# A change to a kernel

A Trainium2 kernel in raw Bass for eight cores. Each change is traced through the code before it is run; then its result is given, and at the end why.

## The inputs

From the reference program:

~~~python
D_MODEL = 1024
BATCH = 4
SEQ = 4096
DEPTH = 1
MEM_LEN = 256
EPS = 1e-6
CONV_WIDTH = CONV_HEADS = None
CONV_K = 3
CONV_GROUPS = 8
CONV_DIM = D_MODEL
GM_HEADS = 8
GM_HEAD_DIM = D_MODEL // GM_HEADS
GM_DIM = GM_HEADS * GM_HEAD_DIM
CHUNK = 128
MIX_DIM = CONV_DIM + GM_DIM
IN_DIM = 4 * CONV_DIM + 3 * GM_DIM
X_HEADS = 4
X_HEAD_DIM = D_MODEL // X_HEADS
kernel_name = "hybrid_shortconv_gmlp_memxattn_block"
def setup_inputs(seed: int = 0) -> dict:
    key = jax.random.key(seed)
    ks = jax.random.split(key, 20)
    f32 = jnp.float32
    L = DEPTH
    nrm = lambda k, shape, scale: jax.random.normal(k, shape, f32) * scale
    return {
        "x": nrm(ks[0], (BATCH, SEQ, D_MODEL), 1.0),
        "mem": nrm(ks[1], (BATCH, MEM_LEN, D_MODEL), 1.0),
        "norm_mix_g": 1.0 + nrm(ks[2], (L, D_MODEL), 0.02),
        "w_in": nrm(ks[3], (L, D_MODEL, IN_DIM), D_MODEL ** -0.5),
        "conv_w": nrm(ks[4], (L, CONV_K, CONV_DIM), CONV_K ** -0.5),
        "gm_ln_g": 1.0 + nrm(ks[5], (L, GM_DIM), 0.02),
        "gm_ln_b": nrm(ks[6], (L, GM_DIM), 0.02),
        "gm_ws": nrm(ks[7], (L, GM_HEADS, CHUNK, CHUNK), 0.5 * CHUNK ** -0.5),
        "gm_bs": 1.0 + nrm(ks[8], (L, GM_HEADS, CHUNK), 0.02),
        "w_out": nrm(ks[9], (L, MIX_DIM, D_MODEL), MIX_DIM ** -0.5),
        "norm_x_g": 1.0 + nrm(ks[10], (L, D_MODEL), 0.02),
        "norm_mem_g": 1.0 + nrm(ks[11], (L, D_MODEL), 0.02),
        "w_q": nrm(ks[12], (L, D_MODEL, D_MODEL), D_MODEL ** -0.5),
        "w_kv": nrm(ks[13], (L, D_MODEL, 2 * D_MODEL), D_MODEL ** -0.5),
        "w_xo": nrm(ks[14], (L, D_MODEL, D_MODEL), D_MODEL ** -0.5),
        "norm_final_g": 1.0 + nrm(ks[15], (D_MODEL,), 0.02),
    }
~~~

## The kernel

This version passes the check below. Parts that the changes do not touch are left out, as marked.

~~~python
import numpy as np
from contextlib import ExitStack
import concourse.bass as bass
import concourse.mybir as mybir
from concourse.bass_utils import run_bass_kernel_spmd
F32 = mybir.dt.float32
BF16 = mybir.dt.bfloat16
AF = mybir.ActivationFunctionType
ALU = mybir.AluOpType
EPS = 1e-6
NCORES = 8
TOK = 2048
NT = 16
D = 1024
NSLOT = 7
PF = 3
NXS = 13
STAGE = list(range(5, 16)) + [1, 2]
NX1 = 4
NS2 = 3
REGB = 35200
W_EL = 8192
class Arena:
    def __init__(self, base_ap, nelem):
        self.base = base_ap
        self.n = nelem
        self.off = 0
    def alloc(self, free_shape, dtype):
        n = int(np.prod(free_shape))
        nb = n * (2 if dtype == F32 else 1)
        nb = (nb + 15) // 16 * 16
        assert self.off + nb <= self.n, ("arena overflow", self.off, nb, self.n)
        ap = self.base[:, self.off:self.off + nb]
        self.off += nb
        if dtype == F32:
            ap = ap.bitcast(F32)
        ap = ap[:, 0:n]
        if len(free_shape) == 2:
            ap = ap.rearrange("p (a b) -> p a b", a=free_shape[0])
        elif len(free_shape) == 3:
            ap = ap.rearrange("p (a b c) -> p a b c", a=free_shape[0], b=free_shape[1])
        elif len(free_shape) == 4:
            ap = ap.rearrange("p (a b c d) -> p a b c d", a=free_shape[0], b=free_shape[1], c=free_shape[2])
        return ap
GROUPS = [(kind, j, tg) for tg in range(2) for j in range(2) for kind in ("gc", "xa")]
GROUPS += [(kind, 2, tg) for tg in range(2) for kind in ("gc", "xa")]
GROUPS += [(kind, j, tg) for tg in (2, 3) for j in range(3) for kind in ("gc", "xa")]
GROUPS += [(kind, j, tg) for j in range(3) for tg in range(4) for kind in ("za", "gb")]
for _j in range(3, 8):
    if _j == 4:
        GROUPS += [(kind, c, 0) for kind in ("k", "vt") for c in range(8)]
    GROUPS += [(kind, _j, tg) for tg in range(4) for kind in ("gc", "xa")]
    GROUPS += [(kind, _j, tg) for tg in range(4) for kind in ("za", "gb")]
FOLD = [("M", k, hp) for k in range(8) for hp in range(2)] + [("O", c, cg) for c in range(8) for cg in range(2)]
def zb_groups(j):
    return [g for tg in range(4) for g in (("zb", j, tg), FOLD[4 * j + tg])]
def v_groups(i):
    return [("v", i, tt) for tt in range(4)]
def u_groups(i):
    return [("u", 4 * (i // 4) + hh, i % 4) for hh in range(4)]
for _j in range(7):
    GROUPS += zb_groups(_j)
GROUPS += v_groups(0) + zb_groups(7) + v_groups(1)
for _i in range(6):
    GROUPS += u_groups(_i) + v_groups(_i + 2)
GROUPS += u_groups(6) + u_groups(7)
GNO = {g: n for n, g in enumerate(GROUPS)}
KNO = {}
for _k in ("gc", "xa", "za", "gb", "zb", "v", "u", "k", "vt", "M", "O"):
    for _n, _g in enumerate([g for g in GROUPS if g[0] == _k]):
        KNO[_g] = _n + 1
BLOCKS = [(kind, j) for j in range(3) for kind in ("gc", "xa")]
BLOCKS += [(kind, j) for j in range(3) for kind in ("za", "gb")]
for _j in range(3, 8):
    BLOCKS += [("gc", _j), ("xa", _j), ("za", _j), ("gb", _j)]
BLOCKS += [("zb", j) for j in range(8)]
BLOCKS += [("u", j) for j in range(8)]
BNO = {b: n for n, b in enumerate(BLOCKS)}
COL = {"gb": 0, "gc": 1024, "xa": 2048, "za": 3072, "u": 4096, "zb": 5120}
NORM = list(range(16)) + [17, 18]
NPOS = {i: n + 1 for n, i in enumerate(NORM)}
ON_ACT = [1, 2, 5, 9, 13]
ON_DVE = [i for i in NORM if i not in ON_ACT]
def build_program():
    nc = bass.Bass("TRN2", target_bir_lowering=False)
    def din(name, shape):
        return nc.dram_tensor(name, list(shape), F32, kind="ExternalInput").ap()
    x_d = din("x", [TOK, D])
    xh_d = din("xh", [128, 16])
    mem_d = din("mem", [256, D])
    w_in_d = din("w_in", [48 * 128, D])
    w_v_d = din("w_v", [D, D])
    w_out_d = din("w_out", [2048, D])
    w_qt_d = din("w_qt", [D, D])
    w_kv_d = din("w_kv", [D, 2048])
    w_xo_d = din("w_xo", [D, D])
# ... lines 97 to 108 left out
    out_d = nc.dram_tensor("out", [TOK, D], F32, kind="ExternalOutput").ap()
# ... lines 110 to 114 left out
    with ExitStack() as es:
        def sb(name, shape, dt):
            return es.enter_context(nc.sbuf_tensor("sb_" + name, list(shape), dt))
        def sem(name):
            return es.enter_context(nc.semaphore("s_" + name))
        regA = sb("regA", [128, 16400], BF16)
        mixT = sb("mixT", [128, 16, 2048], BF16)
        wout = sb("wout", [128, 16, 1024], BF16)
        kT = sb("kT", [128, 8, 256], BF16)
# ... lines 124 to 131 left out
        mhalf = sb("mhalf", [128, 4], F32)
        regB = sb("regB", [128, REGB], BF16)
        psf = [es.enter_context(nc.psum_tensor("ps%d" % b, [128, 512], F32)) for b in range(8)]
        psT = {b: psf[b][:, :].bitcast(BF16) for b in range(4, 8)}
        hT = regA[:, 0:16400].rearrange("p (k n) -> p k n", k=8)
        wkv = wout[:, :, :].rearrange("p j n -> p (j n)").rearrange("p (k n) -> p k n", k=8)
        wqt = wout[:, 0:8, :]
        wxo = wout[:, 8:16, :]
        wv = [wout[:, 4 * cg:4 * cg + 4, :].rearrange("p j n -> p (j n)").rearrange("p (k n) -> p k n", k=8)
              for cg in range(2)]
        vo = regB[:, 0:W_EL].rearrange("p (k n) -> p k n", k=8)
        ar = Arena(regB, REGB)
        ybuf = ar.alloc([2, 2050], BF16)
        gcs = ar.alloc([2, 512], BF16)
        gch = ar.alloc([16], BF16)
        ccv = ar.alloc([2, 512], BF16)
        gbc = ar.alloc([2, 512], BF16)
        gbs = ar.alloc([2, 512], BF16)
        mT = ar.alloc([8, 256], BF16)
        assert ar.off >= W_EL, ar.off
        x1_off = ar.off
        hn = ar.alloc([4, 1024], BF16)
        sqj = ar.alloc([2, 1024], BF16)
        gmixb = ar.alloc([1024], F32)
        wsb = ar.alloc([8, 128], BF16)
        trilb = ar.alloc([128], BF16)
        late_end = ar.off
        wblk = ar.alloc([NSLOT, 8, 128], BF16)
        gv0 = ar.alloc([4, 512], BF16)
        nmr = ar.alloc([2, 16], F32)
        spt = ar.alloc([2, 512], BF16)
        gub = ar.alloc([2, 512], BF16)
        stt = ar.alloc([2, 16, 6], F32)
        mvv = ar.alloc([2, 16, 2], F32)
        rs4 = ar.alloc([2, 16], F32)
        tm4 = ar.alloc([2, 16], F32)
        ngm = ar.alloc([2, 16], F32)
        epsb = ar.alloc([1], F32)
        gmix8 = ar.alloc([8], F32)
        xh = ar.alloc([8, 2], F32)
        sqh = ar.alloc([8, 2], F32)
        xhg = ar.alloc([8, 2], F32)
        hsum = ar.alloc([2], F32)
        hroot = ar.alloc([2], F32)
        hrs = ar.alloc([2], F32)
        ss = ar.alloc([19], F32)
        rs = ar.alloc([19], F32)
        tms = ar.alloc([19], F32)
        Rb = ar.alloc([8, 128], F32)
        WcT = ar.alloc([8, 128], BF16)
        gv = [gv0, kT[:, :, :].rearrange("p c m -> p (c m)").rearrange("p (a b) -> p a b", a=4)]
        grow = Rb.rearrange("p h s -> p (h s)")
        ident32 = WcT.rearrange("p h t -> p (h t)").bitcast(F32)[:, 0:128]
        ones32 = wsb.rearrange("p h s -> p (h s)").bitcast(F32)[:, 0:128]
        ar.off = x1_off
        km = ar.alloc([8, 1024], BF16)
        assert ar.off <= late_end, (ar.off, late_end)
        ar = Arena(regA, 16400)
        x1 = ar.alloc([NX1, 1024], F32)
        gfin = ar.alloc([1024], F32)
        x1b = ar.alloc([2, 1024], BF16)
        x1T = ar.alloc([2, 8, 128], BF16)
        sq2 = ar.alloc([1024], BF16)
        ar = Arena(regB, late_end + NSLOT * 1024)
        ar.off = late_end
        Pb = ar.alloc([2, 1024], BF16)
        PT = ar.alloc([2, 8, 128], BF16)
        ssa = ar.alloc([NS2], F32)
        ssb = ar.alloc([NS2], F32)
        tma = ar.alloc([NS2], F32)
        tmb = ar.alloc([NS2], F32)
        rsa = ar.alloc([NS2], F32)
        rsb = ar.alloc([NS2], F32)
        smx = ar.alloc([2, 4], F32)
        nmx = ar.alloc([2, 4], F32)
        den = ar.alloc([2, 4], F32)
        rden = ar.alloc([2, 4], F32)
        def xst(i):
            return mixT[:, STAGE[i % NXS if i < 16 else i - 14], :].bitcast(F32)
        def yrow(j):
            if j == 2:
                return mixT[:, 3:5, :].rearrange("p j n -> p (j n)")[:, 0:2050]
            return ybuf[:, j % 2, :]
        def haloat(j):
            return 4 * j if j < 3 else 0
        def tbank(i):
            return psT[4 + i % 4]
        def dst_of(i):
            if i < 16:
                return hT, 2 + i * 128, 0, 128
            return mT, (i - 17) * 128, 0, 128
        s_ident, s_grow, s_gmem, s_gx = sem("ident"), sem("grow"), sem("gmem"), sem("gx")
        s_convw, s_lng, s_lnb, s_bsb = sem("convw"), sem("lng"), sem("lnb"), sem("bsb")
        s_wsb, s_tril, s_gfin = sem("wsb"), sem("tril"), sem("gfin")
        s_x = {i: sem("x%d" % i) for i in NORM}
        s_wb = [sem("wb%d" % n) for n in range(NSLOT)]
        s_wkv = [sem("wkv%d" % n) for n in range(4)]
        s_wout = [sem("wout%d" % n) for n in range(4)]
        s_wqt, s_wxo = sem("wqt"), sem("wxo")
        s_wv = [sem("wv%d" % n) for n in range(2)]
        s_x1 = [sem("x1_%d" % n) for n in range(NX1)]
        s_st = [sem("st%d" % n) for n in range(NX1)]
        s_xh, s_gmix8 = sem("xh"), sem("gmix8")
        s_const, s_idb, s_gp, s_gmixb = sem("const"), sem("idb"), sem("gp"), sem("gmixb")
        s_sd, s_rsm = sem("sd"), sem("rsm")
        s_hq, s_hs, s_hm, s_hd = sem("hq"), sem("hs"), sem("hm"), sem("hd")
        s_hr, s_hg, s_hh = sem("hr"), sem("hg"), sem("hh")
        s_sq, s_tms, s_rs, s_hn, s_T = sem("sq"), sem("tms"), sem("rs"), sem("hn"), sem("T")
        s_hTa, s_hTd = sem("hTa"), sem("hTd")
        s_mm = sem("mm")
        s_of = {k: sem("ev_" + k) for k in ("gc", "xa", "za", "gb", "zb", "v", "u", "k", "vt", "M", "O")}
        s_halo, s_gch, s_yh = sem("halo"), sem("gch"), sem("yh")
        s_cv, s_gbc, s_a = sem("cv"), sem("gbc"), sem("a")
        s_wsm, s_wsT, s_wct, s_wsum, s_rb = sem("wsm"), sem("wsT"), sem("wct"), sem("wsum"), sem("rb")
        s_st4, s_mv, s_t4, s_r4, s_p4, s_n4 = sem("st4"), sem("mv"), sem("t4"), sem("r4"), sem("p4"), sem("n4")
        s_ab, s_sp, s_spt, s_bu, s_b = sem("ab"), sem("sp"), sem("spt"), sem("bu"), sem("b")
        s_s1, s_xa1, s_sqa, s_tma, s_rsa = sem("s1"), sem("xa1"), sem("sqa"), sem("tma"), sem("rsa")
        s_xb, s_nT, s_tb, s_sc, s_mx, s_nb = sem("xb"), sem("nT"), sem("tb"), sem("sc"), sem("mx"), sem("nb")
        s_E, s_rd, s_P, s_PT, s_pt, s_xo = sem("E"), sem("rd"), sem("P"), sem("PT"), sem("pt"), sem("xo")
        s_dx, s_dp = [sem("dx0"), sem("dx1")], [sem("dp0"), sem("dp1")]
        s_xa2, s_sqb, s_tmb, s_rsb, s_fin = sem("xa2"), sem("sqb"), sem("tmb"), sem("rsb"), sem("fin")
        def back_of(i):
            return (s_hTa, ON_ACT.index(i) + 1) if i in ON_ACT else (s_hTd, ON_DVE.index(i) + 1)
        def n_act(upto):
            return len([i for i in ON_ACT if i in upto])
        def n_dve(upto):
            return len([i for i in ON_DVE if i in upto])
        def ringno(j, tg):
            return 4 * j + tg
        def pairno(j, tg):
            return KNO["gc", j, tg] - 1
        def haloes(j):
            return max(1, j - 1)
        def head(m):
            return 4 * (m // 16) + m % 4, m // 4 % 4
        S1B, SCB, OUTB, XTB, PTB = (6, 7), (0, 1), (2, 3), 4, 5
        SPB = (3, 4, 5)
        def pe_transpose(e, i):
            e.wait_ge(s_hn, NPOS[i])
            before = [t for t in NORM[:NPOS[i] - 1] if t % 4 == i % 4]
            if before:
                gone, val = back_of(before[-1])
                e.wait_ge(gone, val)
            pT = tbank(i)
            for kc in range(8):
                ins = e.transpose(out=pT[:, kc * 128:(kc + 1) * 128], in_=hn[:, i % 4, kc * 128:(kc + 1) * 128],
                                  identity=ident[:])
            ins.then_inc(s_T, 1)
        def pe_bank(e, g):
            n = GNO[g]
            if n >= 3:
                was = GROUPS[n - 3]
                e.wait_ge(s_of[was[0]], KNO[was])
            return psf[n % 3]
        def pe_group(e, kind, j, tg):
            bi = BNO[kind, j]
            slot = bi % NSLOT
            if tg == 0:
                e.wait_ge(s_wb[slot], 16 * (bi // NSLOT + 1))
            ps = pe_bank(e, (kind, j, tg))
            for k in range(8):
                ins = e.matmul(out=ps[:, :], lhsT=wblk[:, slot, k, :], rhs=hT[:, k, 2 + tg * 512:2 + (tg + 1) * 512],
                               start=(k == 0), stop=(k == 7))
            ins.then_inc(s_mm, 1)
        def pe_piece(e, kind, j, tg, tt):
            bi = BNO[kind, j]
            slot = bi % NSLOT
            if tt == 0:
                if tg == 0:
                    e.wait_ge(s_wb[slot], 16 * (bi // NSLOT + 1))
                pe_bank(e, (kind, j, tg))
            there, val = back_of(4 * tg + tt)
            e.wait_ge(there, val)
            ps = psf[GNO[kind, j, tg] % 3]
            lo = 2 + (4 * tg + tt) * 128
            for k in range(8):
                ins = e.matmul(out=ps[:, tt * 128:(tt + 1) * 128], lhsT=wblk[:, slot, k, :], rhs=hT[:, k, lo:lo + 128],
                               start=(k == 0), stop=(k == 7))
            if tt == 3:
                ins.then_inc(s_mm, 1)
        def pe_hsum(e):
            e.wait_ge(s_const, 4)
            e.wait_ge(s_hs, 1)
            e.matmul(out=psf[3][:, 16:18], lhsT=ones32, rhs=hsum[:], start=True, stop=True).then_inc(s_hm, 1)
        def pe_halo(e, j):
            if j == 0:
                e.wait_ge(s_hh, 1)
            if j >= 3:
                e.wait_ge(s_gch, haloes(j - 1))
            c = haloat(j)
            for kind, off in (("gc", c), ("xa", c + 2)):
                slot = BNO[kind, j] % NSLOT
                for k in range(8):
                    ins = e.matmul(out=psf[3][:, off:off + 2], lhsT=wblk[:, slot, k, :], rhs=hT[:, k, 0:2],
                                   start=(k == 0), stop=(k == 7))
            if j >= 2:
                ins.then_inc(s_halo, 1)
        def pe_kv(e):
            e.wait_ge(s_hTd, len(ON_DVE))
            for n in range(16):
                kind, c = ("k", n) if n < 8 else ("vt", n - 8)
                if n % 4 == 0:
                    e.wait_ge(s_wkv[n // 4], 16)
                ps = pe_bank(e, (kind, c, 0))
                for k in range(8):
                    ins = e.matmul(out=ps[:, 0:256], lhsT=wkv[:, k, n * 128:(n + 1) * 128], rhs=mT[:, k, :],
                                   start=(k == 0), stop=(k == 7))
                ins.then_inc(s_mm, 1)
        def pe_fold(e, g):
            kind, a, b = g
            ps = pe_bank(e, g)
            if kind == "M":
                if (a, b) == (0, 0):
                    e.wait_ge(s_wqt, 16)
                    e.wait_ge(s_of["k"], 8)
                for hh in range(2):
                    h = 2 * b + hh
                    for kk in range(2):
                        ins = e.matmul(out=ps[:, hh * 256:(hh + 1) * 256], lhsT=wqt[:, 2 * h + kk, a * 128:(a + 1) * 128],
                                       rhs=kT[:, 2 * h + kk, :], start=(kk == 0), stop=(kk == 1))
            else:
                if (a, b) == (0, 0):
                    e.wait_ge(s_wxo, 16)
                    e.wait_ge(s_of["vt"], 8)
                h, mt = divmod(a, 2)
                for kk in range(2):
                    ins = e.matmul(out=ps[:, :], lhsT=vT[:, 2 * h + kk, mt * 128:(mt + 1) * 128],
                                   rhs=wxo[:, 2 * h + kk, b * 512:(b + 1) * 512], start=(kk == 0), stop=(kk == 1))
            ins.then_inc(s_mm, 1)
        def pe_v(e, i):
            cg, tg = divmod(i, 4)
            if tg == 0:
                e.wait_ge(s_wv[cg], 16)
            for tt in range(4):
                ps = pe_bank(e, ("v", i, tt))
                lo = 2 + (4 * tg + tt) * 128
                for k in range(8):
                    ins = e.matmul(out=ps[:, :], lhsT=hT[:, k, lo:lo + 128], rhs=wv[cg][:, k, :],
                                   start=(k == 0), stop=(k == 7))
                ins.then_inc(s_mm, 1)
        def pe_sp(e, m):
            i, hh = divmod(m, 4)
            j, tg = head(m)
            e.wait_ge(s_ab, 16 * i + 12 + hh + 1)
            if m == 0:
                e.wait_ge(s_rb, 8)
            if m >= 3:
                e.wait_ge(s_spt, m - 2)
            for ck in range(4):
                ins = e.matmul(out=psf[SPB[m % 3]][:, ck * 128:(ck + 1) * 128],
                               lhsT=gv[i % 2][:, ck, hh * 128:(hh + 1) * 128], rhs=WcT[:, j, :], start=True, stop=True)
            ins.then_inc(s_sp, 1)
        def pe_s1(e, t, cg):
            if t >= 1:
                e.wait_ge(s_xa1, 2 * (t - 1) + cg + 1)
            if t % 4 == 0 and cg == 0:
                e.wait_ge(s_b, 4 * (4 + t // 4) + 4)
            for n, jc in enumerate((8, 9, 10, 11, 12, 13, 14, 15, 0, 1, 2, 3, 4, 5, 6, 7)):
                if t == 0 and cg == 0 and jc % 4 == 0:
                    e.wait_ge(s_wout[jc // 4], 16)
                ins = e.matmul(out=psf[S1B[cg]][:, :], lhsT=mixT[:, jc, t * 128:(t + 1) * 128],
                               rhs=wout[:, jc, cg * 512:(cg + 1) * 512], start=(n == 0), stop=(n == 15))
            ins.then_inc(s_s1, 1)
        def pe_xT(e, t):
            e.wait_ge(s_xb, t + 1)
            e.wait_ge(s_spt, 32)
            for kc in range(8):
                ins = e.transpose(out=psT[4][:, kc * 128:(kc + 1) * 128], in_=x1b[:, t % 2, kc * 128:(kc + 1) * 128],
                                  identity=ident[:])
            ins.then_inc(s_nT, 1)
        def pe_scores(e, t, b):
# ... lines 403 to 406 left out
            if t == 0:
                e.wait_ge(s_of["u"], 32)
                e.wait_ge(s_of["v"], 32)
            else:
                e.wait_ge(s_E, 4 * (t - 1) + 2 * b + 2)
            for k in range(8):
# ... lines 413 to 415 left out
        def pe_PT(e, t):
            e.wait_ge(s_P, 4 * t + 4)
            if t == 15:
                e.wait_ge(s_pt, 1)
            for c in range(8):
                ins = e.transpose(out=psT[5][:, c * 128:(c + 1) * 128], in_=Pb[:, t % 2, c * 128:(c + 1) * 128],
                                  identity=ident[:])
            ins.then_inc(s_PT, 1)
        def pe_out(e, t, cg):
            if cg == 0 and t < 14:
                e.wait_ge(s_dp[t % 2], 16 * (t // 2 + 1))
            if cg == 0 and t >= 14:
                e.wait_ge(s_pt, t - 13)
            if t >= 1:
                e.wait_ge(s_xa2, 2 * (t - 1) + cg + 1)
            for c in range(8):
                ins = e.matmul(out=psf[OUTB[cg]][:, :], lhsT=PT[:, t % 2, c, :], rhs=vo[:, c, cg * 512:(cg + 1) * 512],
                               start=(c == 0), stop=(c == 7))
            ins.then_inc(s_xo, 1)
# ... lines 435 to 579 left out
        def act_square(e, i):
            n = NPOS[i]
            e.wait_ge(s_x[i], 16)
            if n >= 3:
                e.wait_ge(s_sq, n - 1)
            e.activation(out=sqj[:, n % 2, :], in_=xst(i), func=AF.Square,
                         accum_out=ss[:, n - 1:n]).then_inc(s_sq, 1)
            if i < 16:
                e.wait_ge(s_sq, n + 1)
                e.activation(out=tms[:, n - 1:n], in_=ss[:, n - 1:n], func=AF.Sqrt, scale=1.0 / D,
                             bias=epsb[:, :]).then_inc(s_sd, 1)
        def act_hsquare(e):
            e.wait_ge(s_xh, 16)
            e.activation(out=sqh, in_=xh, func=AF.Square).then_inc(s_hq, 1)
        def act_hroot(e):
            e.wait_ge(s_hm, 1)
            e.activation(out=hroot[:], in_=psf[3][:, 16:18], func=AF.Sqrt, scale=1.0 / D,
                         bias=epsb[:, :]).then_inc(s_hd, 1)
        def act_back(e, i):
            dst, lo, src, n = dst_of(i)
            e.wait_ge(s_T, NPOS[i])
            pv = tbank(i).rearrange("p (k t) -> p k t", k=8)
            e.activation(out=dst[:, :, lo:lo + n], in_=pv[:, :, src:src + n], func=AF.Copy).then_inc(s_hTa, 1)
        def act_evict(e, g, out, func, width=512):
            n = GNO[g]
            e.wait_ge(s_mm, n + 1)
            e.activation(out=out, in_=psf[n % 3][:, 0:width], func=func).then_inc(s_of[g[0]], 1)
        def act_gc(e, j, tg):
            s = pairno(j, tg)
            if s >= 2:
                e.wait_ge(s_of["xa"], s - 1)
            act_evict(e, ("gc", j, tg), gcs[:, s % 2, :], AF.Copy)
        def act_halo(e, j):
            e.wait_ge(s_halo, haloes(j))
            if j >= 3:
                e.wait_ge(s_yh, j)
            n = 12 if j < 3 else 4
            e.activation(out=gch[:, 0:n], in_=psf[3][:, 0:n], func=AF.Copy).then_inc(s_gch, 1)
        def act_gb(e, j, tg):
            s = ringno(j, tg)
            if s >= 2:
                e.wait_ge(s_gbc, s - 1)
            act_evict(e, ("gb", j, tg), gbs[:, tg % 2, :], AF.Copy)
        def act_v(e, i, tt):
            if i >= 2 and tt == 0:
                e.wait_ge(s_sp, 4 * (i - 2) + 4)
            act_evict(e, ("v", i, tt), gv[i % 2][:, tt, :], AF.Gelu_apprx_tanh)
        def act_u(e, m):
            if m >= 2:
                e.wait_ge(s_bu, m - 1)
            act_evict(e, ("u",) + head(m), gub[:, m % 2, :], AF.Gelu_apprx_tanh)
        def act_norm(e, i, lo, hi):
            for q in range(lo, hi):
                tt, hh = divmod(q, 4)
                if q == lo or q == 8:
                    e.wait_ge(s_n4, 2 * i + q // 8 + 1)
                piece = gv[i % 2][:, tt, hh * 128:(hh + 1) * 128]
                e.activation(out=piece, in_=piece, func=AF.Identity, scale=rs4[:, i % 2, q:q + 1],
                             bias=nmr[:, i % 2, q:q + 1]).then_inc(s_ab, 1)
        def act_sqa(e, t):
            e.wait_ge(s_xa1, 2 * t + 2)
            if t == 15:
                e.wait_ge(s_sqa, t)
            elif t >= 3:
                e.wait_ge(s_sqb, t - 2)
            elif t > 0:
                e.wait_ge(s_sqa, t)
            e.activation(out=sq2, in_=x1[:, t % NX1, :], func=AF.Square,
                         accum_out=ssa[:, t % NS2:t % NS2 + 1]).then_inc(s_sqa, 1)
        def act_sqb(e, t):
            e.wait_ge(s_xa2, 2 * t + 2)
            e.wait_ge(s_sqa, t + 3 if t < 12 else NT)
            if t > 12:
                e.wait_ge(s_sqb, t)
            e.activation(out=sq2, in_=x1[:, t % NX1, :], func=AF.Square,
                         accum_out=ssb[:, t % NS2:t % NS2 + 1]).then_inc(s_sqb, 1)
        def act_exp(e, t):
            for h in range(4):
                if h % 2 == 0:
                    e.wait_ge(s_nb, 2 * t + h // 2 + 1)
                if t >= 2 and h == 0:
                    e.wait_ge(s_dp[t % 2], 16 * (t // 2))
                e.activation(out=Pb[:, t % 2, h * 256:(h + 1) * 256],
                             in_=psf[SCB[h // 2]][:, (h % 2) * 256:(h % 2 + 1) * 256], func=AF.Exp,
                             scale=rsa[:, t % NS2:t % NS2 + 1], bias=nmx[:, t % 2, h:h + 1],
                             accum_out=den[:, t % 2, h:h + 1]).then_inc(s_E, 1)
        def act_PT(e, t):
            e.wait_ge(s_PT, t - 13)
            e.wait_ge(s_xo, 2 * (t - 1))
            e.activation(out=PT[:, t % 2, :, :].rearrange("p c t -> p (c t)"), in_=psT[5][:, :],
                         func=AF.Copy).then_inc(s_pt, 1)
# ... lines 671 to 686 left out
        def act_prog(e):
            e.wait_ge(s_const, 4)
            e.activation(out=sqj[:, 1, 0:1], in_=epsb[:, :], func=AF.Sqrt).then_inc(s_sq, 1)
            e.wait_ge(s_sq, 1)
        def act_main(e):
# ... lines 692 to 724 left out
            for j in range(3):
                act_gc(e, j, 3)
            e.wait_ge(s_hn, n_act(range(16)) + n_dve(range(16)))
            e.wait_ge(s_sq, 17)
            for j in range(3):
                for tg in range(4):
                    act_evict(e, ("za", j, tg), mixT[:, j, tg * 512:(tg + 1) * 512], AF.Silu)
                    act_gb(e, j, tg)
                if j == 0:
                    act_square(e, 17)
                    act_square(e, 18)
            for j in range(3, 8):
# ... lines 737 to 745 left out
                if j == 3:
                    e.wait_ge(s_cv, 36)
                    e.wait_ge(s_hn, len(NORM))
                    e.wait_ge(s_sq, len(NORM) + 1)
                if j == 4:
                    e.wait_ge(s_wsT, 1)
                    e.activation(out=WcT.rearrange("p h t -> p (h t)"), in_=psT[4][:, :], func=AF.Copy).then_inc(s_wct, 1)
                for tg in range(4):
                    act_evict(e, ("za", j, tg), mixT[:, j, tg * 512:(tg + 1) * 512], AF.Silu)
                    act_gb(e, j, tg)
            for j in range(8):
# ... lines 757 to 759 left out
                for tg in range(4):
                    act_evict(e, ("zb", j, tg), mixT[:, 8 + j, tg * 512:(tg + 1) * 512], AF.Silu)
                    if j == 7:
                        act_norm(e, 0, 2 * tg, 2 * tg + 2)
# ... lines 764 to 783 left out
        def dve_hn(e, i):
            n = NPOS[i]
            if n == 1:
                e.wait_ge(s_gmixb, 2)
            before = [t for t in NORM[:n - 1] if t % 4 == i % 4]
            if i < 16:
# ... lines 790 to 792 left out
                if before:
                    e.wait_ge(s_T, NPOS[before[-1]])
                ins = e.scalar_tensor_tensor(out=hn[:, i % 4, :], in0=xst(i), scalar=rs[:, n - 1:n], in1=gmixb,
                                             op0=ALU.mult, op1=ALU.mult)
            else:
                e.wait_ge(s_rsm, i - 16)
                e.wait_ge(s_T, NPOS[before[-1]])
                ins = e.tensor_scalar(out=hn[:, i % 4, :], in0=xst(i), scalar1=rs[:, n - 1:n], scalar2=None, op0=ALU.mult)
            ins.then_inc(s_hn, 1)
        def dve_hsum(e):
            e.wait_ge(s_gmix8, 16)
            e.wait_ge(s_hq, 1)
            e.tensor_tensor(out=xhg, in0=xh, in1=gmix8[:, :].unsqueeze(2).broadcast_to([128, 8, 2]),
                            op=ALU.mult).then_inc(s_hg, 1)
            e.tensor_reduce(out=hsum[:], in_=sqh.rearrange("p k t -> p t k"), op=ALU.add,
                            axis=mybir.AxisListType.X).then_inc(s_hs, 1)
        def dve_hnorm(e):
            e.wait_ge(s_hd, 1)
            e.reciprocal(out=hrs[:], in_=hroot[:]).then_inc(s_hr, 1)
            e.wait_ge(s_hr, 1)
            e.wait_ge(s_hg, 1)
            e.tensor_tensor(out=hT[:, :, 0:2], in0=xhg, in1=hrs[:, :].unsqueeze(1).broadcast_to([128, 8, 2]),
                            op=ALU.mult).then_inc(s_hh, 1)
        def dve_back(e, i):
            dst, lo, src, n = dst_of(i)
            e.wait_ge(s_T, NPOS[i])
            pv = tbank(i).rearrange("p (k t) -> p k t", k=8)
            if i < 16:
                ins = e.tensor_copy(out=dst[:, :, lo:lo + n], in_=pv[:, :, src:src + n])
            else:
                ins = e.tensor_tensor(out=dst[:, :, lo:lo + n], in0=pv[:, :, src:src + n],
                                      in1=gmem[:, :].unsqueeze(2).broadcast_to([128, 8, n]), op=ALU.mult)
            ins.then_inc(s_hTd, 1)
        def dve_y(e, j, tg):
            n = GNO["xa", j, tg]
            s = pairno(j, tg)
            e.wait_ge(s_of["gc"], s + 1)
            e.wait_ge(s_mm, n + 1)
            if j >= 3 and tg == 0:
                e.wait_ge(s_cv, 12 * (j - 1))
            e.tensor_tensor(out=yrow(j)[:, 2 + tg * 512:2 + (tg + 1) * 512], in0=psf[n % 3][:, :],
                            in1=gcs[:, s % 2, :], op=ALU.mult).then_inc(s_of["xa"], 1)
        def dve_yh(e, j):
            e.wait_ge(s_gch, haloes(j))
            c = haloat(j)
            e.tensor_tensor(out=yrow(j)[:, 0:2], in0=gch[:, c:c + 2], in1=gch[:, c + 2:c + 4], op=ALU.mult).then_inc(s_yh, 1)
# ... lines 839 to 860 left out
        def dve_fold(e, g):
# ... lines 862 to 868 left out
            if kind == "M":
                ins = e.tensor_scalar(out=km[:, a, b * 512:(b + 1) * 512], in0=psf[n % 3][:, :], scalar1=gx[:, a:a + 1],
                                      scalar2=None, op0=ALU.mult)
            else:
                ins = e.tensor_copy(out=vo[:, a, b * 512:(b + 1) * 512], in_=psf[n % 3][:, :])
            ins.then_inc(s_of[kind], 1)
        def dve_sp(e, m):
            j, tg = head(m)
            mix = mixT[:, 8 + j, tg * 512:(tg + 1) * 512]
            e.wait_ge(s_sp, m + 1)
            if m >= 2:
# ... lines 880 to 887 left out
        def dve_stats(e, i, tt):
            par = i % 2
            e.wait_ge(s_of["v"], 4 * i + tt + 1)
            if i >= 2 and tt == 0:
                e.wait_ge(s_mv, 16 * (i - 1))
                e.wait_ge(s_n4, 2 * (i - 1))
            for hh in range(4):
                e.bn_stats(out=stt[:, par, 4 * tt + hh, :],
                           in_=gv[par][:, tt, hh * 128:(hh + 1) * 128]).then_inc(s_st4, 1)
            e.wait_ge(s_st4, 16 * i + 4 * tt + 4)
            for hh in range(4):
                e.bn_aggr(out=mvv[:, par, 4 * tt + hh, :], in_=stt[:, par, 4 * tt + hh, :]).then_inc(s_mv, 1)
        def dve_add1(e, t, cg):
            if cg == 0:
                e.wait_ge(s_x1[t % NX1], 16 * (t // NX1 + 1))
            e.wait_ge(s_s1, 2 * t + cg + 1)
            e.tensor_tensor(out=x1[:, t % NX1, cg * 512:(cg + 1) * 512], in0=psf[S1B[cg]][:, :],
                            in1=x1[:, t % NX1, cg * 512:(cg + 1) * 512], op=ALU.add).then_inc(s_xa1, 1)
        def dve_cast(e, t):
            e.wait_ge(s_xa1, 2 * t + 2)
            if t >= 2:
                e.wait_ge(s_dx[t % 2], 16 * (t // 2))
            e.tensor_copy(out=x1b[:, t % 2, :], in_=x1[:, t % NX1, :]).then_inc(s_xb, 1)
        def dve_xT(e, t):
            e.wait_ge(s_nT, 1)
            e.wait_ge(s_sc, 2 * (t - 1))
            e.tensor_copy(out=x1T[:, t % 2, :, :].rearrange("p k t -> p (k t)"), in_=psT[4][:, :]).then_inc(s_tb, 1)
        def dve_max(e, t, b):
            e.wait_ge(s_sc, 2 * t + b + 1)
            e.tensor_reduce(out=smx[:, t % 2, 2 * b:2 * b + 2],
                            in_=psf[SCB[b]][:, :].rearrange("p (h m) -> p h m", h=2), op=ALU.max,
                            axis=mybir.AxisListType.X).then_inc(s_mx, 1)
            e.wait_ge(s_mx, 2 * t + b + 1)
            if b == 0:
                e.wait_ge(s_rsa, t + 1)
            e.tensor_scalar(out=nmx[:, t % 2, 2 * b:2 * b + 2], in0=smx[:, t % 2, 2 * b:2 * b + 2],
                            scalar1=rsa[:, t % NS2:t % NS2 + 1], scalar2=-1.0, op0=ALU.mult,
                            op1=ALU.mult).then_inc(s_nb, 1)
        def dve_share(e, t):
            for b in range(2):
                e.wait_ge(s_E, 4 * t + 2 * b + 2)
                e.reciprocal(out=rden[:, t % 2, 2 * b:2 * b + 2], in_=den[:, t % 2, 2 * b:2 * b + 2]).then_inc(s_rd, 1)
                e.wait_ge(s_rd, 2 * t + b + 1)
                for h in (2 * b, 2 * b + 1):
                    e.tensor_scalar(out=Pb[:, t % 2, h * 256:(h + 1) * 256], in0=Pb[:, t % 2, h * 256:(h + 1) * 256],
                                    scalar1=rden[:, t % 2, h:h + 1], scalar2=None, op0=ALU.mult).then_inc(s_P, 1)
        def dve_add2(e, t, cg):
            e.wait_ge(s_xo, 2 * t + cg + 1)
            e.tensor_tensor(out=x1[:, t % NX1, cg * 512:(cg + 1) * 512], in0=psf[OUTB[cg]][:, :],
                            in1=x1[:, t % NX1, cg * 512:(cg + 1) * 512], op=ALU.add).then_inc(s_xa2, 1)
        def dve_fin(e, t):
            if t == 0:
                e.wait_ge(s_gfin, 16)
            e.wait_ge(s_rsb, t + 1)
            e.scalar_tensor_tensor(out=x1[:, t % NX1, :], in0=x1[:, t % NX1, :], scalar=rsb[:, t % NS2:t % NS2 + 1],
                                   in1=gfin, op0=ALU.mult, op1=ALU.mult).then_inc(s_fin, 1)
# ... lines 944 to 1071 left out
                    for tt in range(4):
                        dve_stats(e, i + 2, tt)
            dve_attention(e)
        def pool_rs(e, i):
            n = NPOS[i]
            e.wait_ge(s_sq, n + 1)
            e.tensor_scalar(out=tms[:, n - 1:n], in0=ss[:, n - 1:n], scalar1=1.0 / D, scalar2=EPS, op0=ALU.mult,
                            op1=ALU.add).then_inc(s_tms, 1)
            e.wait_ge(s_tms, i - 16)
            e.tensor_tensor(out=rs[:, n - 1:n], in0=tms[:, n - 1:n], in1=mhalf[:, 0:1], op=ALU.pow).then_inc(s_rsm, 1)
        def pool_blocks(e, lo, hi):
            for bi in range(lo, min(hi, len(BLOCKS))):
                slot = bi % NSLOT
                if bi >= NSLOT:
                    kind, j = BLOCKS[bi - NSLOT]
                    last = GNO[kind, j, 3] + 1
                    if kind in ("gc", "xa") and j < 3:
                        e.wait_ge(s_halo, 1)
                    e.wait_ge(s_mm, last)
                kind, j = BLOCKS[bi]
                col = COL[kind] + j * 128
                e.dma_start(out=wblk[:, slot, :, :],
                            in_=w_in_d[col:col + 128, :].rearrange("p (k n) -> p k n", k=8)).then_inc(s_wb[slot], 16)
        def pool_mix(e, j, tg):
            s = ringno(j, tg)
            mix = mixT[:, j, tg * 512:(tg + 1) * 512]
            e.wait_ge(s_gbc, s + 1)
            e.wait_ge(s_of["za"], s + 1)
            e.tensor_tensor(out=mix, in0=mix, in1=gbc[:, tg % 2, :], op=ALU.mult).then_inc(s_a, 1)
        def pool_stats(e, i, half):
            par = i % 2
            lo, hi = 8 * half, 8 * half + 8
            e.wait_ge(s_mv, 16 * i + hi)
            if i >= 2:
                e.wait_ge(s_ab, 16 * (i - 2) + hi)
            e.tensor_scalar(out=tm4[:, par, lo:hi], in0=mvv[:, par, lo:hi, 1], scalar1=EPS, scalar2=None,
                            op0=ALU.add).then_inc(s_t4, 1)
            e.tensor_scalar(out=ngm[:, par, lo:hi], in0=mvv[:, par, lo:hi, 0], scalar1=-1.0, scalar2=None,
                            op0=ALU.mult).then_inc(s_p4, 1)
            e.wait_ge(s_t4, 2 * i + half + 1)
            e.tensor_tensor(out=rs4[:, par, lo:hi], in0=tm4[:, par, lo:hi],
                            in1=mhalf[:, 0:1].broadcast_to([128, 8]), op=ALU.pow).then_inc(s_r4, 1)
            e.wait_ge(s_r4, 2 * i + half + 1)
            e.wait_ge(s_p4, 2 * i + half + 1)
            e.tensor_tensor(out=nmr[:, par, lo:hi], in0=ngm[:, par, lo:hi], in1=rs4[:, par, lo:hi],
                            op=ALU.mult).then_inc(s_n4, 1)
        def pool_u(e, m):
            j, tg = head(m)
            mix = mixT[:, 8 + j, tg * 512:(tg + 1) * 512]
            e.wait_ge(s_of["u"], m + 1)
            e.tensor_tensor(out=mix, in0=mix, in1=gub[:, m % 2, :], op=ALU.mult).then_inc(s_bu, 1)
        def pool_wout(e, g):
            e.dma_start(out=wout[:, 4 * g:4 * g + 4, :], in_=w_out_v[:, 4 * g:4 * g + 4, :]).then_inc(s_wout[g], 16)
        def pool_rsa(e, t):
            sl = t % NS2
            e.wait_ge(s_sqa, t + 1)
            if t >= 3:
                e.wait_ge(s_E, 4 * (t - 2))
            e.tensor_scalar(out=tma[:, sl:sl + 1], in0=ssa[:, sl:sl + 1], scalar1=256.0 / D, scalar2=256.0 * EPS,
                            op0=ALU.mult, op1=ALU.add).then_inc(s_tma, 1)
            e.wait_ge(s_tma, t + 1)
            e.tensor_tensor(out=rsa[:, sl:sl + 1], in0=tma[:, sl:sl + 1], in1=mhalf[:, 0:1],
                            op=ALU.pow).then_inc(s_rsa, 1)
        def pool_rsb(e, t):
            sl = t % NS2
            e.wait_ge(s_sqb, t + 1)
            if t >= 3:
                e.wait_ge(s_fin, t - 2)
            e.tensor_scalar(out=tmb[:, sl:sl + 1], in0=ssb[:, sl:sl + 1], scalar1=1.0 / D, scalar2=EPS, op0=ALU.mult,
                            op1=ALU.add).then_inc(s_tmb, 1)
            e.wait_ge(s_tmb, t + 1)
            e.tensor_tensor(out=rsb[:, sl:sl + 1], in0=tmb[:, sl:sl + 1], in1=mhalf[:, 0:1],
                            op=ALU.pow).then_inc(s_rsb, 1)
        def pool_prog(e):
            e.memset(mhalf[:], -0.5).then_inc(s_const, 1)
            e.memset(onesb[:], 1.0).then_inc(s_const, 1)
            e.memset(ones32, 1.0).then_inc(s_const, 1)
            e.memset(epsb, EPS).then_inc(s_const, 1)
            for bi, i in ((0, 0), (1, 1), (2, 2), (3, 3), (4, 6), (5, 7), (6, 10)):
                e.wait_ge(s_x[i], 16)
                pool_blocks(e, bi, bi + 1)
            e.wait_ge(s_const, 4)
            loaded = 7
            bi = 6
            for gi, (j, half) in enumerate([(j, 1) for j in range(3)] + [(j, half) for j in range(3, 8) for half in range(2)]):
                pool_blocks(e, loaded, bi + 2 + PF)
                loaded = max(loaded, min(bi + 2 + PF, len(BLOCKS)))
                if 1 <= gi <= 4:
                    cg = gi - 1
                    e.dma_start(out=wkv[:, :, cg * 512:(cg + 1) * 512],
                                in_=w_kv_v[:, :, cg * 512:(cg + 1) * 512]).then_inc(s_wkv[cg], 16)
                if gi == 1:
                    e.wait_ge(s_hh, 1)
                    e.dma_start(out=wsb.rearrange("p h s -> p (h s)"), in_=ws_d).then_inc(s_wsb, 16)
                    e.dma_start(out=trilb, in_=tril_d).then_inc(s_tril, 16)
                if (j, half) == (5, 0):
                    e.wait_ge(s_mm, GNO["vt", 7, 0] + 1)
                    e.dma_start(out=wqt, in_=w_qt_v).then_inc(s_wqt, 16)
                if (j, half) == (6, 0):
                    e.dma_start(out=wxo, in_=w_xo_v).then_inc(s_wxo, 16)
                if half == 1:
                    for tg in range(4):
                        pool_mix(e, j, tg)
                if gi == 0:
                    pool_rs(e, 17)
                    pool_rs(e, 18)
                bi += 2
            for j in range(8):
                pool_blocks(e, loaded, bi + 1 + PF)
                loaded = max(loaded, min(bi + 1 + PF, len(BLOCKS)))
                if j == 4:
                    e.wait_ge(s_mm, GNO["M", 7, 1] + 1)
                    for cg in range(2):
                        e.dma_start(out=wv[cg], in_=w_v_v[:, :, cg * 512:(cg + 1) * 512]).then_inc(s_wv[cg], 16)
                bi += 1
            pool_stats(e, 0, 0)
            pool_stats(e, 0, 1)
            pool_blocks(e, loaded, len(BLOCKS) - 1)
            e.wait_ge(s_mm, GNO[FOLD[-1]] + 1)
            pool_wout(e, 2)
            pool_wout(e, 3)
            pool_stats(e, 1, 0)
            pool_stats(e, 1, 1)
            for i in range(8):
                for hh in range(4):
                    pool_u(e, 4 * i + hh)
                if i == 2:
                    e.wait_ge(s_mm, GNO["v", 3, 3] + 1)
                    pool_wout(e, 0)
                if i == 3:
                    pool_blocks(e, len(BLOCKS) - 1, len(BLOCKS))
                if i < 6:
                    pool_stats(e, i + 2, 0)
                    pool_stats(e, i + 2, 1)
                if i == 5:
                    e.wait_ge(s_mm, GNO["v", 7, 3] + 1)
                    pool_wout(e, 1)
            for n in range(NT - 1):
                if n >= 3:
                    pool_rsb(e, n - 3)
                pool_rsa(e, n)
            pool_rsa(e, 15)
            for t in range(12, NT):
                pool_rsb(e, t)
        def sp_x(e, i):
            if i < 16:
                if i >= 4:
                    e.wait_ge(s_x[i - 2 if i < 8 else i - 3], 16)
                if i >= NXS:
                    e.wait_ge(s_hn, NPOS[i - NXS])
                e.dma_start(out=xst(i), in_=x_d[i * 128:(i + 1) * 128, :]).then_inc(s_x[i], 16)
            else:
                e.wait_ge(s_hn, NPOS[i - 14])
                e.dma_start(out=xst(i), in_=mem_d[(i - 17) * 128:(i - 16) * 128, :]).then_inc(s_x[i], 16)
        def sp_x1(e, t):
            xl = t % NX1
            if t >= NX1:
                e.wait_ge(s_st[xl], 16 * (t // NX1))
            e.dma_start(out=x1[:, xl, :], in_=x_d[t * 128:(t + 1) * 128, :]).then_inc(s_x1[xl], 16)
        def sp_store(e, t):
            xl = t % NX1
            e.wait_ge(s_fin, t + 1)
            e.dma_start(out=out_d[t * 128:(t + 1) * 128, :], in_=x1[:, xl, :]).then_inc(s_st[xl], 16)
        def sp_xT(e, t):
            e.wait_ge(s_xb, t + 1)
            if t >= 2:
                e.wait_ge(s_sc, 2 * (t - 1))
            e.dma_start_transpose(out=x1T[:, t % 2, :, :], in_=x1b[:, t % 2, :]).then_inc(s_dx[t % 2], 16)
        def sp_PT(e, t):
            e.wait_ge(s_P, 4 * t + 4)
            if t >= 2:
                e.wait_ge(s_xo, 2 * (t - 1))
            e.dma_start_transpose(out=PT[:, t % 2, :, :], in_=Pb[:, t % 2, :]).then_inc(s_dp[t % 2], 16)
        def sp_prog(e):
            e.dma_start(out=grow[0:1, :], in_=gmix_d).then_inc(s_grow, 16)
            e.dma_start(out=ident32, in_=ident_d).then_inc(s_ident, 16)
            for i in range(4):
                sp_x(e, i)
            e.dma_start(out=xh.rearrange("p k t -> p (k t)"), in_=xh_d).then_inc(s_xh, 16)
            e.dma_start(out=gmix8[:], in_=gmix8_d).then_inc(s_gmix8, 16)
            for i in range(4, 16):
                sp_x(e, i)
            e.dma_start(out=convw[:], in_=convw_d).then_inc(s_convw, 16)
            e.dma_start(out=gmem[:], in_=gmem_d).then_inc(s_gmem, 16)
            for i in (17, 18):
                sp_x(e, i)
            e.dma_start(out=gx[:], in_=gx_d).then_inc(s_gx, 16)
            e.dma_start(out=lng[:], in_=lng_d).then_inc(s_lng, 16)
            e.dma_start(out=lnb[:], in_=lnb_d).then_inc(s_lnb, 16)
            e.dma_start(out=Rb.rearrange("p h s -> p (h s)"), in_=bsb_d).then_inc(s_bsb, 16)
            e.wait_ge(s_mm, len(GROUPS))
            for t in range(2):
                sp_x1(e, t)
            e.dma_start(out=gfin, in_=gfin_d).then_inc(s_gfin, 16)
            for t in range(2, NX1):
                sp_x1(e, t)
            for n in range(NT):
                if 2 <= n:
                    sp_PT(e, n - 2)
                if n >= 3:
                    sp_store(e, n - 3)
                if n < NT - 1:
                    sp_xT(e, n)
                if 3 <= n < NT - 1:
                    sp_x1(e, n + 1)
            for t in range(NT - 3, NT):
                sp_store(e, t)
            for xl in range(NX1):
                e.wait_ge(s_st[xl], 16 * (NT // NX1))
        with nc.Block() as block:
            @block.tensor
            def _(e):
                pe_prog(e)
            @block.scalar
            def _(e):
                act_prog(e)
                act_main(e)
            @block.vector
            def _(e):
                dve_prog(e)
            @block.gpsimd
            def _(e):
                pool_prog(e)
            @block.sync
            def _(e):
                sp_prog(e)
    return nc
_CACHE = {}
def _prep_inputs(inp):
    f = lambda a: np.ascontiguousarray(np.asarray(a, dtype=np.float32))
    x = f(inp["x"])
    mem = f(inp["mem"])
    vec8 = lambda v: f(np.asarray(v, dtype=np.float32).reshape(8, 128).T)
    common = {
        "w_in": f(np.concatenate([np.asarray(inp["w_in"][0], dtype=np.float32)[:, :5120],
                                  np.asarray(inp["w_in"][0], dtype=np.float32)[:, 6144:]], axis=1)
                  .reshape(8, 128, 48, 128).transpose(2, 1, 0, 3).reshape(48 * 128, D)),
        "w_v": f(np.asarray(inp["w_in"][0], dtype=np.float32)[:, 5120:6144]),
        "w_out": f(inp["w_out"][0]),
        "w_qt": f(np.asarray(inp["w_q"][0], dtype=np.float32).T),
        "w_kv": f(inp["w_kv"][0]),
        "w_xo": f(inp["w_xo"][0]),
        "gx": vec8(inp["norm_x_g"][0]),
        "gmem": vec8(inp["norm_mem_g"][0]),
        "gfin": f(np.broadcast_to(np.asarray(inp["norm_final_g"], dtype=np.float32)[None, :], (128, D))),
        "gmix": f(np.asarray(inp["norm_mix_g"][0], dtype=np.float32)[None, :]),
        "gmix8": vec8(inp["norm_mix_g"][0]),
        "convw": f(np.asarray(inp["conv_w"][0], dtype=np.float32).reshape(3, 8, 128).transpose(2, 1, 0).reshape(128, 24)),
        "lng": vec8(inp["gm_ln_g"][0]),
        "lnb": vec8(inp["gm_ln_b"][0]),
        "ws": f(np.asarray(inp["gm_ws"][0], dtype=np.float32).transpose(1, 0, 2).reshape(128, 1024)),
        "bsb": f(np.broadcast_to(np.asarray(inp["gm_bs"][0], dtype=np.float32).reshape(1, 1024), (128, 1024))),
        "tril": f(np.tril(np.ones((128, 128), dtype=np.float32))),
        "ident": f(np.eye(128, dtype=np.float32)),
    }
    in_maps = []
    for c in range(NCORES):
        b, half = divmod(c, 2)
        xs = x[b, half * TOK:(half + 1) * TOK]
# ... lines 1331 to 1337 left out
        in_maps.append(m)
    return in_maps
def kernel(**inputs):
    in_maps = _prep_inputs(inputs)
    if "nc" not in _CACHE:
        _CACHE["nc"] = build_program()
    nc = _CACHE["nc"]
    res = run_bass_kernel_spmd(nc, in_maps, core_ids=list(range(NCORES)))
    out = np.empty((4, 4096, D), dtype=np.float32)
    for c in range(NCORES):
        b, half = divmod(c, 2)
        out[b, half * TOK:(half + 1) * TOK] = np.asarray(res.results[c]["out"], dtype=np.float32)
    return out
~~~

## The check

Each version is built for the chip and then run in the instruction-level simulator with its race detector on. The run must end, and the outputs must be finite and agree with the reference within bounds. A version can fail by a data race, a semaphore race, a deadlock, NaN or inf, wrong values, a read of memory that it has not written, or a refusal by the build. The simulator fills memory that was never written with NaN and refuses most reads of bytes that still belong to an earlier tile. The race detector takes semaphore waits and drains, with what follows from them, as order. Queue order serves between TensorE's matmuls and transposes, except in the row-tile case below; on another engine it does not order a compute instruction's write after an earlier compute instruction's read, whatever the distance. It also counts as data races, when nothing orders them, two engines on one PSUM bank and 32-partition quadrant, reads included; two matmuls from different row tiles of one tiling mode into one bank and quadrant; and two Pool instructions in which different Q7 cores both read or both write the same 16 partitions, the cores being counted from each operand's start partition. A wait on an engine's compute instruction covers its earlier compute instructions. Most reads of SBUF or PSUM bytes last written under another tensor's name are refused, padding included.

## Change 1, to the kernel above

~~~diff
--- before.py
+++ after.py
@@ -14,8 +14,10 @@
 D = 1024
 NSLOT = 7
 PF = 3
-NXS = 13
-STAGE = list(range(5, 16)) + [1, 2]
+NXS = 10
+STAGE = list(range(5, 15))
+NCAST = 4
+WSTAGE = [0, 1, 2, 15]
 NX1 = 4
 NS2 = 3
 REGB = 35200
@@ -225,6 +227,7 @@
         s_wsb, s_tril, s_gfin = sem("wsb"), sem("tril"), sem("gfin")
         s_x = {i: sem("x%d" % i) for i in NORM}
         s_wb = [sem("wb%d" % n) for n in range(NSLOT)]
+        s_wf, s_wc = [sem("wf%d" % n) for n in range(NCAST)], sem("wc")
         s_wkv = [sem("wkv%d" % n) for n in range(4)]
         s_wout = [sem("wout%d" % n) for n in range(4)]
         s_wqt, s_wxo = sem("wqt"), sem("wxo")
@@ -258,6 +261,11 @@
             return len([i for i in ON_DVE if i in upto])
         def ringno(j, tg):
             return 4 * j + tg
+        def weights_of(bi):
+            slot = bi % NSLOT
+            return (s_wc, bi + 1) if bi < NCAST else (s_wb[slot], 16 * (bi // NSLOT + (0 if slot < NCAST else 1)))
+        def wst(n):
+            return mixT[:, WSTAGE[n], :].bitcast(F32)
         def pairno(j, tg):
             return KNO["gc", j, tg] - 1
         def haloes(j):
@@ -287,7 +295,8 @@
             bi = BNO[kind, j]
             slot = bi % NSLOT
             if tg == 0:
-                e.wait_ge(s_wb[slot], 16 * (bi // NSLOT + 1))
+                landed, val = weights_of(bi)
+                e.wait_ge(landed, val)
             ps = pe_bank(e, (kind, j, tg))
             for k in range(8):
                 ins = e.matmul(out=ps[:, :], lhsT=wblk[:, slot, k, :], rhs=hT[:, k, 2 + tg * 512:2 + (tg + 1) * 512],
@@ -298,7 +307,8 @@
             slot = bi % NSLOT
             if tt == 0:
                 if tg == 0:
-                    e.wait_ge(s_wb[slot], 16 * (bi // NSLOT + 1))
+                    landed, val = weights_of(bi)
+                    e.wait_ge(landed, val)
                 pe_bank(e, (kind, j, tg))
             there, val = back_of(4 * tg + tt)
             e.wait_ge(there, val)
@@ -1147,7 +1157,10 @@
             e.memset(onesb[:], 1.0).then_inc(s_const, 1)
             e.memset(ones32, 1.0).then_inc(s_const, 1)
             e.memset(epsb, EPS).then_inc(s_const, 1)
-            for bi, i in ((0, 0), (1, 1), (2, 2), (3, 3), (4, 6), (5, 7), (6, 10)):
+            for n in range(NCAST):
+                e.wait_ge(s_wf[n], 16)
+                e.tensor_copy(out=wblk[:, n, :, :].rearrange("p k n -> p (k n)"), in_=wst(n)).then_inc(s_wc, 1)
+            for bi, i in ((4, 6), (5, 7), (6, 10)):
                 e.wait_ge(s_x[i], 16)
                 pool_blocks(e, bi, bi + 1)
             e.wait_ge(s_const, 4)
@@ -1215,14 +1228,18 @@
                 pool_rsb(e, t)
         def sp_x(e, i):
             if i < 16:
-                if i >= 4:
-                    e.wait_ge(s_x[i - 2 if i < 8 else i - 3], 16)
+                if i >= 8:
+                    e.wait_ge(s_x[i - 3], 16)
                 if i >= NXS:
                     e.wait_ge(s_hn, NPOS[i - NXS])
                 e.dma_start(out=xst(i), in_=x_d[i * 128:(i + 1) * 128, :]).then_inc(s_x[i], 16)
             else:
                 e.wait_ge(s_hn, NPOS[i - 14])
                 e.dma_start(out=xst(i), in_=mem_d[(i - 17) * 128:(i - 16) * 128, :]).then_inc(s_x[i], 16)
+        def sp_w(e, n):
+            kind, j = BLOCKS[n]
+            col = COL[kind] + j * 128
+            e.dma_start(out=wst(n), in_=w_in_d[col:col + 128, :]).then_inc(s_wf[n], 16)
         def sp_x1(e, t):
             xl = t % NX1
             if t >= NX1:
@@ -1247,9 +1264,15 @@
             e.dma_start(out=ident32, in_=ident_d).then_inc(s_ident, 16)
             for i in range(4):
                 sp_x(e, i)
+            sp_w(e, 0)
+            sp_w(e, 1)
             e.dma_start(out=xh.rearrange("p k t -> p (k t)"), in_=xh_d).then_inc(s_xh, 16)
             e.dma_start(out=gmix8[:], in_=gmix8_d).then_inc(s_gmix8, 16)
-            for i in range(4, 16):
+            sp_x(e, 4)
+            sp_w(e, 2)
+            sp_x(e, 5)
+            sp_w(e, 3)
+            for i in range(6, 16):
                 sp_x(e, i)
             e.dma_start(out=convw[:], in_=convw_d).then_inc(s_convw, 16)
             e.dma_start(out=gmem[:], in_=gmem_d).then_inc(s_gmem, 16)
~~~

### Trace

1. The diff, hunk by hunk.
 - Constants: `NXS` 13 to 10; `STAGE` becomes mixT rows 5..14; new `NCAST = 4` and `WSTAGE = [0, 1, 2, 15]`.
 - Semaphores: new `s_wf[0..3]` and `s_wc`.
 - Helpers: `weights_of` picks the semaphore and value for a block; `wst(n)` is an fp32 view of one mixT row.
 - `pe_group` and `pe_piece`: the weight wait goes through `weights_of`.
 - `pool_prog`: four fp32 to bf16 `tensor_copy` into wblk slots 0..3 replace the cast DMAs of blocks 0..3 and their waits on `s_x[0..3]`.
 - `sp_x`: tiles 4..7 lose the pacing wait; tiles 10..15 now wait on `s_hn`, where only 13..15 did before. The mem branch is unchanged in text.
 - `sp_w`: a plain DMA of one block into `wst(n)`.
 - `sp_prog`: the four `sp_w` calls interleave with the x loads.

2. Rows of the staging area. `yrow(2)` is rows 3:5, and `STAGE` covers 5..14, `WSTAGE` covers 0, 1, 2, 15. The three sets are disjoint. A row is 2048 bf16, or 1024 fp32, which is one x tile and also one block of 8*128. `wst(n)` and the flattened `wblk[:, n]` are both [128, 1024]. Shapes agree.

3. Operands of the Pool copy. Source and destination are SBUF, fp32 in and bf16 out, and GpSimd has `tensor_copy` on SBUF. The DMA of `sp_w` is fp32 to fp32, so no cast is asked of the sync queue; the Trainium skill's DMA page ties casts to GpSimd, and these moved to a compute copy. Legal.

4. Values of `weights_of`. For bi=0..3 the waits are `s_wc` >= 1..4, and Pool posts them in order with bi. For bi=4: slot 4, `s_wb[4]` >= 16. For bi=7: slot 0, `16*(1+0)` = 16, and slot 0's first DMA is now block 7. For bi=11: slot 4, 32, the second DMA there. For bi=47: slot 5, 16*(6+1) = 112, the seventh DMA. For bi=45: slot 3, 96, the sixth DMA of blocks 10, 17, ... 45. Each wait is for the full count of its own slot. It closes.

5. Can block 7 overwrite slot 0 before the Pool copy or a matmul has finished with it? `pool_blocks(7)` waits `s_mm` for the last gc group of j=0 and `s_halo` >= 1. Those matmuls themselves follow `s_wc` >= 1. It closes.

6. Are rows 0, 1, 2 overwritten by za while Pool still reads them as weights? Act evicts za of j=0 only after `s_mm` of that group, far after groups using blocks 0..3, each of which waited on `s_wc`. PE waits on `s_wc` up to 4 before any za group, since block 3 is ("xa", 1). Row 15 is first written by zb j=7. These rows close.

7. Slot reuse among x tiles. Slot of tile i is i%10. Tile 10 goes to slot 0 (row 5) after `s_hn` >= NPOS[0] = 1; tile 13 to slot 3 (row 8) after `s_hn` >= NPOS[3] = 4; tile 14 to slot 4 (row 9) after >= 5; tile 15 to slot 5 (row 10) after >= 6. `dve_hn` is the last reader of a tile by its chain, since it uses `rs` derived from the square. Tiles 10..15 reuse rows safely.

8. The mem tiles: `xst(i)` uses `i - 14`, so tile 17 is `STAGE[3]` = row 8 and tile 18 is `STAGE[4]` = row 9. Their wait is `e.wait_ge(s_hn, NPOS[i - 14])`: NPOS[3] = 4 and NPOS[4] = 5. With 13 slots, tiles 13, 14, 15 went to slots 0, 1, 2, so tiles 3 and 4 were the last owners of slots 3 and 4. With 10 slots, the last owners are tiles 13 and 14. Does anything else order tile 17's DMA after tile 13 is done?

9. The SP queue between them is all printed: tile 13 (waits `s_x[10]`, `s_hn` >= 4), tile 14 (`s_x[11]`, `s_hn` >= 5), tile 15 (`s_x[12]`, `s_hn` >= 6), `convw`, `gmem` with no waits, then tile 17 with `s_hn` >= 4. That value is already met. No wait covers `s_x[13]`, and none covers `s_hn` >= NPOS[13] = 14. The Trainium skill's DMA page states that two DMAs through the same engine or queue are not ordered; only the completion semaphore orders them. So tile 17's write of row 8 is unordered with tile 13's own write of row 8, and also with the reads of it in `dve_hn(13)`. Tile 18 has the same relation to tile 14 in row 9.

10. Could the left-out lines of `act_main` or `dve_prog` help? A wait on Act or DVE cannot hold SP back, since SP's only gate is `s_hn` >= 4 and that count is reached at the fourth tile. No unseen line closes it.

11. Deadlock, briefly. Pool waits `s_wf[0..3]`, then `s_x[6]`, `s_x[7]`, `s_x[10]`; tile 10 now needs `hn(0)`. Pool's memsets come before the casts, and the printed part of `dve_hn` needs nothing from later Pool work; the `rs` wait is in left-out lines, while the printed `act_square` makes the root for i < 16 on Act. No cycle shows.

12. Weighing. The weight path appears sound in counts and lifetimes. The shrink of the staging ring leaves the mem tiles' wait naming tiles 3 and 4 instead of 13 and 14, so two DMA writes to rows 8 and 9 have no order on any schedule. The race detector should report this; wrong values in the x tiles could follow, but the race is certain and first.

Verdict before the run: it fails with a data race (chance of passing: 3 in 100).

### Result

The version failed with a data race.

~~~text
RaceCondition: Single-core race (core 0)
WRITE(sb_mixT) without proper synchronization with prior op WRITE(sb_mixT) that updates s_x13 to 16, but this WRITE only waited on s_x13 >= 0. Both are SDMA packets (numbered per (queue, engine) ring, over the whole run, in the order their producers registered them): prior is packets on HWDGE queue of SP (qSPDynamicHW) engines 0,1,2,3,4,5,6,7,8,9,10,11,12,13,14,15 (#21 on engine 0); current is packets on HWDGE queue of SP (qSPDynamicHW) engines 0,1,2,3,4,5,6,7,8,9,10,11,12,13,14,15 (#26 on engine 0): same ring (engine 0), but no packet from #21 up to (not including) #26 carries DMB or WB, and  [cut]
Prior Instruction I-7729 :  SP DMACopy out=[dt.float32@sb_mixT_set+8192:[[16384, 128], [1, 1024]]] in=[dt.float32@x_set+1703936:[[1024, 128], [1, 1024]]] queue=qSPDynamicHW mode=Copy oob_is_err=True cce_op=AluOpType.bypass single_packet=False ant_dge_precooked=True  update:S[s_x13]+=16
Current Instruction I-7739 :  SP DMACopy out=[dt.float32@sb_mixT_set+8192:[[16384, 128], [1, 1024]]] in=[dt.float32@mem_set:[[1024, 128], [1, 1024]]] queue=qSPDynamicHW mode=Copy oob_is_err=True cce_op=AluOpType.bypass single_packet=False ant_dge_precooked=True  update:S[s_x17]+=16
~~~

## Trying a fix

Steps 8 and 9 found this: offset 8192 is mixT row 8, prior `s_x13` packet #21 is tile 13, current `s_x17` packet #26 the mem load. The message is cut after "WB, and". The wait must name tiles 13 and 14, hence `NPOS[i - 4]`.

~~~diff
--- before.py
+++ after.py
@@ -1235,5 +1235,5 @@
                 e.dma_start(out=xst(i), in_=x_d[i * 128:(i + 1) * 128, :]).then_inc(s_x[i], 16)
             else:
-                e.wait_ge(s_hn, NPOS[i - 14])
+                e.wait_ge(s_hn, NPOS[i - 4])
                 e.dma_start(out=xst(i), in_=mem_d[(i - 17) * 128:(i - 16) * 128, :]).then_inc(s_x[i], 16)
         def sp_w(e, n):
~~~

Tiles 17 and 18 now wait for `s_hn` 14 and 15, so rows 8 and 9 are rewritten only after tiles 13 and 14 were loaded and read. Act already waits for all sixteen x tiles before `act_square(e, 17)`, and `convw` and `gmem` are issued earlier, so no cycle shows. The remaining risk is a left-out wait of `dve_hn`, which likely covers the square, or a second race in the new weight staging that the first one hid. Chance of passing: 90 in 100.

The patched version passed the check.

The patched version passed in the simulator (it was not run on a chip), so `NPOS[i - 4]` cures the fault: the mem loads now wait for tiles 13 and 14. That the count of `s_hn` also covers each tile's load and its square rests on left-out lines of `dve_hn`; the clean run bears it out. A lower count of `s_hn` would do if `xst` put the mem tiles into slots 6 and 7, last held by tiles 6 and 7. The forecast guessed at a left-out wait of `dve_hn`, and the second race it feared did not appear.

## Why change 1 failed

The deciding rule is the Trainium skill's DMA page: one queue does not order the writes of two DMAs; the earlier one's completion semaphore, or a wait that follows from it, does.

Before the change, tiles 13 to 15 took slots 0 to 2 of thirteen, so tiles 3 and 4 were the last owners of slots 3 and 4. With ten slots the last owners are tiles 13 and 14, but the wait of the mem tiles still named 3 and 4. A chip could be harmed too: tile 17 could land before tile 13 was normalised.

The trace in hindsight. The forecast of the trace was right. Steps 8 and 9 decided it. Step 10 is wrong that SP's only gate is `s_hn` >= 4: tile 15 before it also waits for `s_x[12]` and `s_hn` >= 6. Its conclusion stands, since SP waits for no count of `s_hn` as high as 14 before tile 17's load. Step 11 says that the printed part of `dve_hn` needs nothing from later Pool work; that is true of its direct waits for the x tiles only: for tiles 17 and 18 it waits for `s_rsm`, which `pool_rs` posts after the weight casts. The patched version, which differs from the failing one only in `NPOS[i - 4]`, settles for the simulator the doubts about the weight path in steps 4 to 6, the reuse by tiles 10..15 in step 7, and the deadlock question in step 11. Steps 7 and 11 leaned in part on left-out lines of `dve_hn`, step 11 on the unseen `rs` wait.

To carry over. When a staging ring shrinks, recompute for every later user of its slots, those with hand-written offsets included, who held the slot last, and check that a wait before its write, directly or by what follows from it, covers that owner's load and last read.
